# A change to a kernel

A Trainium2 kernel in Tile for eight cores. Each change is traced through the code before it is run; then its result is given, and at the end why.

## The inputs

From the reference program:

~~~python
D_MODEL = 1024
BATCH = 1
SEQ = 2048
DEPTH = 2
GRID_W = 64
CTX_LEN = 256
N_MIXERS = 2
N_A = (DEPTH + 1) // 2
N_B = DEPTH // 2
N_HEADS = 8
NOPE_DIM = 128
ROPE_DIM = 64
V_DIM = 128
Q_LORA = 384
KV_LORA = 256
ATTN_W = N_HEADS * V_DIM
MLA_IN = Q_LORA + KV_LORA + ROPE_DIM + ATTN_W
ROPE_BASE = 10000.0
Q_BLOCK = 128
CONV_W = D_MODEL
CONV_K = 31
CONV_PAD = CONV_K // 2
EPS = 1e-6
kernel_name = "hybrid_mla_conformer_prefix_dit"
_drawn_inputs = setup_float32
def setup_float32(seed: int = 0) -> dict:
    key = jax.random.key(0)
    ks = iter(jax.random.split(key, 32))
    f32 = jnp.float32
    def nrm(shape, scale):
        return jax.random.normal(next(ks), shape, f32) * scale
    d = D_MODEL
    return {
        "x": nrm((BATCH, SEQ, d), 1.0),
        "c": nrm((BATCH, d), 1.0),
        "ctx": nrm((BATCH, CTX_LEN, d), 1.0),
        "c_ctx": nrm((d,), 1.0),
        "w_mod": nrm((DEPTH, d, 3 * d), 0.3 * d ** -0.5),
        "b_mod": nrm((DEPTH, 3 * d), 0.01),
        "g_pre": 1.0 + nrm((DEPTH, d), 0.02),
        "g_post": 1.0 + nrm((DEPTH, d), 0.02),
        "mla_w_in": nrm((N_A, d, MLA_IN), d ** -0.5),
        "mla_g_q": 1.0 + nrm((N_A, Q_LORA), 0.02),
        "mla_w_uq": nrm((N_A, Q_LORA, N_HEADS * (NOPE_DIM + ROPE_DIM)), Q_LORA ** -0.5),
        "mla_g_kv": 1.0 + nrm((N_A, KV_LORA), 0.02),
        "mla_w_ukv": nrm((N_A, KV_LORA, N_HEADS * (NOPE_DIM + V_DIM)), KV_LORA ** -0.5),
        "mla_w_o": nrm((N_A, ATTN_W, d), ATTN_W ** -0.5),
        "cv_w_in": nrm((N_B, d, 3 * CONV_W), d ** -0.5),
        "cv_w_dw": nrm((N_B, CONV_K, 1, CONV_W), CONV_K ** -0.5),
        "cv_b_dw": nrm((N_B, CONV_W), 0.01),
        "cv_g_ln": 1.0 + nrm((N_B, CONV_W), 0.02),
        "cv_b_ln": nrm((N_B, CONV_W), 0.01),
        "cv_w_o": nrm((N_B, CONV_W, d), CONV_W ** -0.5),
    }
def setup_float32(seed=0):
    import zlib
    import numpy as np
    out = dict(_drawn_inputs(seed))
    spreads = {}
    factors = {'ctx': 5.01,
     'c_ctx': 3.106,
     'b_mod': 3.262,
     'g_pre': 8.0,
     'g_post': 8.0,
     'mla_g_q': 8.0,
     'mla_g_kv': 8.0,
     'cv_b_dw': 46.778,
     'cv_g_ln': 35.909,
     'cv_b_ln': 64.0}
    for name, (base, spread) in spreads.items():
        noise = np.random.default_rng([zlib.crc32(name.encode()), seed]).standard_normal(out[name].shape)
        drawn = base * np.exp(spread * noise) if base else spread * noise
        out[name] = __import__('jax').numpy.asarray(drawn.astype(out[name].dtype))
    for name, factor in factors.items():
        out[name] = (out[name] * factor).astype(out[name].dtype)
    return out
def setup_inputs():
    return {k: jnp.asarray(v).astype(jnp.bfloat16) for k, v in setup_float32(0).items()}
~~~

## The kernel

This version passes the check below.

~~~python
import math
import numpy as np
import concourse.bass as bass
from concourse import mybir
ACT = mybir.ActivationFunctionType
ALU = mybir.AluOpType
AX = mybir.AxisListType
BF = mybir.dt.bfloat16
F16 = mybir.dt.float16
F32 = mybir.dt.float32
CORES = ("core_a", "core_b", "hbm")
GROUPS = [list(range(8))]
EPS = 1e-6
NT = 320
def input_shard_spec():
    return {
        "ctx": (None, CORES, None),
        "w_mod": (None, None, CORES),
        "b_mod": (None, CORES),
        "mla_w_uq": (None, None, CORES),
        "mla_w_ukv": (None, None, CORES),
    }
def _rope_tables():
    half = 32
    freqs = (1.0 / (10000.0 ** (np.arange(0, half, 2, dtype=np.float32) / half))).astype(np.float32)
    t = np.arange(2048)
    rows = (t // 64).astype(np.float32)
    cols = (t % 64).astype(np.float32)
    ar = rows[None, :] * freqs[:, None]
    ac = cols[None, :] * freqs[:, None]
    cos = np.concatenate([np.cos(ar), np.cos(ar), np.cos(ac), np.cos(ac)], 0)
    sin = np.concatenate([-np.sin(ar), np.sin(ar), -np.sin(ac), np.sin(ac)], 0)
    return np.concatenate([cos, sin], 0).astype(np.float16)
def kernel(tc, ins, outs):
    nc = tc.nc
    tq_np = _rope_tables()
    tk_np = np.zeros((8, 128, 288), np.float16)
    for r in range(8):
        tk_np[r, :, 0:256] = tq_np[:, 256 * r:256 * r + 256]
        tk_np[r, 0:64, 256:288] = 1.0
    mask_np = np.ones((8, 128, 32), np.float16)
    mask_np[0, :, 0:16] = 0.0
    mask_np[7, :, 16:32] = 0.0
    e_np = (np.arange(128)[:, None] % 64 == np.arange(128)[None, :] % 64).astype(np.float16)
    i32_np = (0.5 * (np.arange(128)[:, None] % 32 == np.arange(32)[None, :])).astype(np.float16)
    eye_np = np.eye(128, dtype=np.float16)
    tq_d = nc.inline_tensor((tq_np.astype(np.float32) / math.sqrt(192.0)).astype(np.float16), name="ropeq")
    tk_d = nc.inline_tensor(tk_np, name="ropek")
    mask_d = nc.inline_tensor(mask_np, name="halomask")
    e_d = nc.inline_tensor(e_np, name="foldmat")
    i32_d = nc.inline_tensor(i32_np, name="eyestack")
    eye_d = nc.inline_tensor(eye_np, name="eye16")
    u_dram = nc.dram_tensor("u_scratch", [1024, 288], F16, kind="Internal")
    wd_dram = nc.dram_tensor("wd_scratch", [1024, 32], BF, kind="Internal")
    pool_cm = tc.sbuf_pool(name="sb", bufs=1)
    psum_cm = tc.psum_pool(name="ps", bufs=1)
    with pool_cm as sb, psum_cm as ps:
        cur = [0]
        def alloc(shape, dt, name, at=None):
            n = mybir.dt.size(dt)
            for s in shape[1:]:
                n *= s
            n = (n + 31) // 32 * 32
            if at is None:
                off = cur[0]
                cur[0] += n
            else:
                off = at[0]
                at[0] += n
            return sb.tile(shape, dt, name=name, offset=off)
        banks = [ps.tile([128, 512], F32, name=f"bank{i}") for i in range(8)]
        ident = alloc([128, 128], F16, "ident")
        identb = alloc([128, 128], BF, "identb")
        ones = alloc([128, 128], BF, "ones")
        emat = alloc([128, 128], F16, "emat")
        i32m = alloc([128, 32], F16, "i32m")
        maskt = alloc([128, 32], F16, "maskt")
        eps = alloc([128, 1], F32, "eps")
        vecs = alloc([128, 56], F32, "vecs")
        mall0 = alloc([128, 8, 6], F32, "mall0")
        mall1 = alloc([128, 8, 4], F32, "mall1")
        msend0 = alloc([128, 6], F32, "msend0")
        msend1 = alloc([128, 4], F32, "msend1")
        coef = alloc([128, 64], F32, "coef")
        gp1 = alloc([1, 1024], BF, "gp1")
        gg1bc = alloc([128, 1024], F16, "gg1bc")
        xT = alloc([128, 8, NT], BF, "xT")
        sg = alloc([128, 8, 288], F16, "sg")
        wo = alloc([128, 8, 1024], BF, "wo")
        cwo = alloc([128, 8, 1024], BF, "cwo")
        r_x = [cur[0] - 16384]
        xin2 = alloc([128, 3, 1024], BF, "xin2", r_x)
        wc = alloc([128, 256, 32], F16, "wc")
        osend = alloc([128, 8, 288], F16, "osend")
        ot = alloc([128, 8, 288], F16, "ot")
        small = alloc([128, 64], F32, "small")
        sxx = alloc([128, 288], F32, "sxx")
        r1 = [cur[0]]
        win = alloc([128, 8, 704], BF, "win", r1)
        wm0 = alloc([128, 8, 384], BF, "wm0", r1)
        wm1 = alloc([128, 8, 384], BF, "wm1", r1)
        wkr = alloc([128, 8, 128], BF, "wkr", r1)
        r1b = [cur[0]]
        cwin = alloc([128, 8, 2048], BF, "cwin", r1b)
        r1g = [max(r1[0], r1b[0])]
        r1h = [r1g[0]]
        wing = alloc([128, 8, 1024], BF, "wing", r1g)
        cwing = alloc([128, 8, 1024], BF, "cwing", r1h)
        r1_end = r1g[0]
        r2_start = r1_end
        r2 = [r2_start]
        kvall = alloc([128, 3, 8, 288], F16, "kvall", r2)
        cqall = alloc([128, 3, 8, 256], F16, "cqall", r2)
        h = alloc([128, 8, NT], F16, "h", r2)
        wd = alloc([32, 1024], BF, "wd", r2)
        wdT = alloc([128, 8, 32], BF, "wdT", r2)
        wv = alloc([128, 8, 4, 8], BF, "wv", r2)
        r2f = [r2[0]]
        xin = alloc([128, 3, 1024], BF, "xin", r2f)
        vrow = alloc([56, 128], BF, "vrow", r2f)
        xn = alloc([128, 3, 1024], F16, "xn", r2f)
        cvec = alloc([128, 2, 8], BF, "cvec", r2f)
        csil = alloc([128, 8, 2], F16, "csil", r2f)
        csig = alloc([128, 2, 8], F32, "csig", r2f)
        bmt = alloc([1, 2, 384], BF, "bmt", r2f)
        rs0 = alloc([128, NT], F16, "rs0", r2f)
        lnt = alloc([128, NT], F32, "lnt", r2f)
        lsq = alloc([128, 5, 288], BF, "lsq", r2f)
        rsq = alloc([128, 2, 288], F16, "rsq", r2f)
        kvsend = alloc([128, 3, 288], F16, "kvsend", r2f)
        cqsend = alloc([128, 3, 256], F16, "cqsend", r2f)
        tk = alloc([128, 288], F16, "tk", r2f)
        abk = alloc([128, 288], F16, "abk", r2f)
        r2b = [r2[0]]
        ab = alloc([128, 512], F16, "ab", r2b)
        pt_ = [alloc([128, 2304], F16, f"p{i}", r2b) for i in range(2)]
        ptr = [alloc([128, 18, 128], F16, f"ptr{i}", r2b) for i in range(3)]
        on = [alloc([128, 128], F16, f"on{i}", r2b) for i in range(2)]
        mx = [alloc([128, 8], F32, f"mx{i}", r2b) for i in range(4)]
        r2a = [max(r2f[0], r2b[0])]
        uq = alloc([128, 3, 256], BF, "uq", r2a)
        ukv = alloc([128, 2, 256], BF, "ukv", r2a)
        qn = alloc([128, 2048], F16, "qn", r2a)
        qr = alloc([128, 2048], F16, "qr", r2a)
        kn = alloc([128, 2304], F16, "kn", r2a)
        v = alloc([128, 18, 129], F16, "v", r2a)
        tq = alloc([128, 2048], F16, "tq", r2a)
        r2c = [r2_start]
        og = alloc([128, 8, 288], F16, "og", r2c)
        yg = alloc([128, 8, 288], F16, "yg", r2c)
        ysq = alloc([128, 4, 288], BF, "ysq", r2c)
        yg2 = alloc([128, 4, 288], BF, "yg2", r2c)
        xy = alloc([128, 4, 288], BF, "xy", r2c)
        x1 = alloc([128, 8, 288], F16, "x1", r2c)
        h1 = alloc([128, 8, 288], F16, "h1", r2c)
        rsy = alloc([128, 288], F16, "rsy", r2c)
        rs1 = alloc([128, 288], F16, "rs1", r2c)
        lny = alloc([128, 288], F32, "lny", r2c)
        s1t = alloc([128, 288], F32, "s1t", r2c)
        x1tok = alloc([128, 2, 1024], F16, "x1tok", r2c)
        usb = alloc([128, 8, 288], F16, "usb", r2c)
        usig = alloc([128, 2, 288], F16, "usig", r2c)
        ush = alloc([128, 3, 4, 264], F16, "ush", r2c)
        gs = alloc([128, 8, 256], F16, "gs", r2c)
        cT = alloc([128, 8, 256], F16, "cT", r2c)
        csq = alloc([128, 8, 256], BF, "csq", r2c)
        mu = alloc([128, 256], F32, "mu", r2c)
        mu16 = alloc([128, 256], F16, "mu16", r2c)
        var = alloc([128, 256], F32, "var", r2c)
        rl = alloc([128, 256], F16, "rl", r2c)
        z = alloc([128, 8, 256], F16, "z", r2c)
        dg = alloc([128, 8, 128], BF, "dg", r2c)
        yf = alloc([128, 2, 1024], F16, "yf", r2c)
        outsb = alloc([128, 2, 1024], BF, "outsb", r2c)
        r2d = [r1[0] * 0 + cur[0]]
        every = [alloc([128, 8, 1024], BF, f"every{t}", r2d) for t in range(2)]
        E_ = mybir.EngineType
        order_cm = tc.manual_schedule(engines={E_.PE, E_.DVE, E_.Activation, E_.SP, E_.Pool})
        with order_cm:
            pid = nc.sync.partition_id()
            xd = ins["x"][0]
            nc.scalar.preload_act_table_set("silu_and_others")
            nc.sync.dma_start(out=xin[:, 0, :], in_=xd[bass.ds(pid * 256, 128), :])
            nc.sync.dma_start(out=xin[:, 1, :], in_=xd[bass.ds(pid * 256 + 128, 128), :])
            nc.scalar.dma_start(out=cvec[:, 0, :], in_=ins["c"][0].rearrange("(p k) -> p k", p=128))
            nc.scalar.dma_start(out=cvec[:, 1, :], in_=ins["c_ctx"].rearrange("(p k) -> p k", p=128))
            nc.scalar.dma_start(out=xin[32:64, 2, :], in_=ins["ctx"][0])
            nc.sync.dma_start(out=xin[0:16, 2, :], in_=xd[bass.ds((pid * 256 + 2032) % 2048, 16), :])
            nc.sync.dma_start(out=xin[16:32, 2, :], in_=xd[bass.ds((pid * 256 + 256) % 2048, 16), :])
            nc.sync.dma_start(out=wm0[:], in_=ins["w_mod"][0].rearrange("(p k) n -> p k n", p=128))
            nc.scalar.dma_start(out=ident[:], in_=eye_d[:, :])
            nc.gpsimd.dma_start(out=vrow[0:8, :], in_=ins["g_pre"][0].rearrange("(k n) -> k n", n=128))
            nc.gpsimd.dma_start(out=bmt[:], in_=ins["b_mod"][:, :].unsqueeze(0))
            for i, ap in enumerate([ins["g_pre"][1], ins["g_post"][0], ins["cv_b_dw"][0], ins["cv_g_ln"][0], ins["cv_b_ln"][0]]):
                nc.gpsimd.dma_start(out=vrow[8 * i + 8:8 * i + 16, :], in_=ap.rearrange("(k n) -> k n", n=128))
            nc.gpsimd.dma_start(out=vrow[48:51, :], in_=ins["mla_g_q"][0].rearrange("(k n) -> k n", n=128))
            nc.gpsimd.dma_start(out=vrow[51:53, :], in_=ins["mla_g_kv"][0].rearrange("(k n) -> k n", n=128))
            nc.vector.memset(ones[:], 1.0)
            nc.vector.memset(eps[:], EPS)
            nc.vector.memset(small[:, 0:3], 1024.0)
            nc.vector.memset(v[:, :, 128:129], 1.0)
            nc.vector.memset(wdT[:], 0.0)
            nc.vector.memset(osend[:, 0, 0:16], 0.0)
            nc.vector.memset(osend[:, 7, 16:32], 0.0)
            w = ins["mla_w_in"][0].rearrange("(k p) n -> p k n", p=128)
            nc.sync.dma_start(out=win[:, 0:4, :], in_=w[:, 0:4, 0:704])
            nc.sync.dma_start(out=tk[:], in_=tk_d[bass.ds(pid, 1), :, :].rearrange("o p n -> p (o n)"))
            nc.sync.dma_start(out=emat[:], in_=e_d[:, :])
            nc.scalar.activation(csil[:].rearrange("p k s -> p s k"), cvec[:], ACT.Silu)
            nc.scalar.preload_act_table_set("natural_log_exp_and_others")
            mps = banks[7]
            def modulation(l, wm, ns):
                for i in range(3):
                    o = mps[:, i * 2:i * 2 + ns]
                    for k in range(8):
                        nc.tensor.matmul(o, lhsT=wm[:, k, 128 * i:128 * i + 128], rhs=csil[:, k, 0:ns], start=k == 0, stop=False)
                    nc.tensor.matmul(o, lhsT=bmt[0:1, l, 128 * i:128 * i + 128], rhs=ones[0:1, 0:ns], start=False, stop=True)
            def gather(dst, src, pattern):
                with tc.collective(replica_groups=GROUPS, shared_outs=[dst], sems=1) as cc:
                    (recv,) = cc.sems
                    inc = cc.remote_dma_broadcast_einops(dst, src, remote_sem=recv, repeat=pattern)
                    cc.wait_inc(recv, inc, acquire=[dst])
            def rstd(out, src, tmp, n):
                nc.scalar.activation(tmp, src, ACT.Ln, bias=eps[0:tmp.shape[0], :], scale=1.0 / n)
                nc.scalar.activation(out, tmp, ACT.Exp, scale=-0.5)
            nc.scalar.activation(xn[:, 0, :].bitcast(BF), xin[:, 0, :], ACT.Square, accum_out=small[:, 0:1])
            nc.vector.tensor_copy(identb[:], ident[:])
            nc.vector.tensor_tensor_reduce(xn[:, 1, :].bitcast(BF), xin[:, 1, :], xin[:, 1, :], 1.0, 0.0, ALU.mult, ALU.add, small[:, 1:2])
            nc.scalar.activation(xn[0:64, 2, :].bitcast(BF), xin[0:64, 2, :], ACT.Square, accum_out=small[0:64, 2:3])
            rstd(small[:, 8:11], small[:, 0:3], small[:, 4:7], 1024)
            modulation(0, wm0, 2)
            nc.vector.tensor_copy(msend0[:], mps[:, 0:6])
            for t in range(3):
                np_ = 128 if t < 2 else 64
                nc.vector.tensor_scalar(xn[0:np_, t, :], xin[0:np_, t, :], small[0:np_, 8 + t:9 + t], None, op0=ALU.mult)
            gather(mall0[:], msend0[:], "R p f -> S p R f")
            nc.gpsimd.memset(win[0:1, 4, 0:1], 0.0)
            nc.sync.dma_start(out=win[:, 4:8, :], in_=w[:, 4:8, 0:704])
            nc.sync.dma_start(out=uq[:, :, 0:192], in_=ins["mla_w_uq"][0].rearrange("(k p) n -> p k n", p=128))
            nc.sync.dma_start(out=ukv[:], in_=ins["mla_w_ukv"][0].rearrange("(k p) n -> p k n", p=128))
            nc.sync.dma_start(out=wing[:, :, 0:512], in_=w[:, :, 704:1216])
            nc.sync.dma_start(out=tq[:], in_=tq_d[:, :])
            vps = banks[6][:].bitcast(BF)
            nc.tensor.transpose(vps[:, 0:8], vrow[0:8, :], identb[0:8, 0:8])
            nc.vector.tensor_copy(vecs[:, 0:8], vps[:, 0:8])
            G_PRE0, G_PRE1, G_POST0, B_DW, G_LN, B_LN = (vecs[:, 8 * i:8 * i + 8] for i in range(6))
            g_q = vecs[:, 48:51]
            g_kv = vecs[:, 51:53]
            m0 = mall0[:].rearrange("p r (i s) -> p (r i) s", s=2)
            a_x, a_c, gg0, a1 = (coef[:, 8 * i:8 * i + 8] for i in range(4))
            nc.vector.scalar_tensor_tensor(a_x, m0[:, 8:16, 0], 1.0, G_PRE0, op0=ALU.add, op1=ALU.mult)
            nc.vector.scalar_tensor_tensor(a_c, m0[:, 8:16, 1], 1.0, G_PRE0, op0=ALU.add, op1=ALU.mult)
            side = banks[4][:].bitcast(F16)[:, 0:512].rearrange("p (k n) -> p k n", n=64)
            for k in range(8):
                ks = slice(128 * k, 128 * k + 128)
                nc.tensor.transpose(side[:, k, :], xn[0:64, 2, ks], ident[0:64, 0:64])
            for k in range(8):
                bk = banks[k % 4][:].bitcast(F16)
                ks = slice(128 * k, 128 * k + 128)
                nc.tensor.transpose(bk[:, 0:128], xn[:, 0, ks], ident[:])
                nc.tensor.transpose(bk[:, 128:256], xn[:, 1, ks], ident[:])
                nc.vector.tensor_scalar(h[:, k, 32:288], bk[:, 0:256], a_x[:, k:k + 1], m0[:, k, 0:1], op0=ALU.mult, op1=ALU.add)
                nc.scalar.activation(h[:, k, 288:320], side[:, k, 32:64], ACT.Identity, bias=m0[:, k, 1:2], scale=a_c[:, k:k + 1])
            nc.vector.tensor_tensor(h[:, :, 0:32], side[:, :, 0:32], a_x.unsqueeze(2).to_broadcast([128, 8, 32]), op=ALU.mult)
            nc.vector.tensor_tensor(h[:, :, 0:32], h[:, :, 0:32], m0[:, 0:8, 0].unsqueeze(2).to_broadcast([128, 8, 32]), op=ALU.add)
            def rotate(eng, wt, s0, d0):
                src = wt[:, :, s0:s0 + 64].rearrange("p k (a b i) -> p k a b i", a=2, b=2)
                dst = wt[:, :, d0:d0 + 64].rearrange("p k (a b i) -> p k a b i", a=2, b=2)
                return src, dst
            nc.vector.tensor_copy(wkr[:, :, 0:64], win[:, :, 640:704])
            src = win[:, :, 640:704].rearrange("p k (a b i) -> p k a b i", a=2, b=2)
            dst = wkr[:, :, 64:128].rearrange("p k (a b i) -> p k a b i", a=2, b=2)
            for b in range(2):
                nc.vector.tensor_copy(dst[:, :, :, b, :], src[:, :, :, 1 - b, :])
            kvps = [banks[6][:, 0:288], banks[5][:, 0:288]]
            krps = banks[4][:, 0:288]
            sk = banks[7][:, 0:288]
            cqps = [banks[1][:, 0:256], banks[1][:, 256:512], banks[2][:, 0:256]]
            for k in range(8):
                for j in range(2):
                    nc.tensor.matmul(kvps[j], lhsT=win[:, k, 384 + 128 * j:512 + 128 * j], rhs=h[:, k, 32:320], start=k == 0, stop=k == 7)
            for j in range(2):
                nc.scalar.activation(lsq[:, j, :], kvps[j], ACT.Square)
            for k in range(8):
                nc.tensor.matmul(krps, lhsT=wkr[:, k, :], rhs=h[:, k, 32:320], start=k == 0, stop=k == 7)
            for j in range(2):
                nc.tensor.matmul(sk, lhsT=ones[:], rhs=lsq[:, j, :], start=j == 0, stop=j == 1)
            nc.vector.tensor_tensor(abk[:], krps, tk[:], op=ALU.mult)
            rstd(rsq[:, 0, :], sk, lnt[:, 0:288], 256)
            vps = banks[3][:].bitcast(BF)
            nc.tensor.transpose(vps[:, 608:661], vrow[0:53, :], identb[0:53, 0:53])
            nc.vector.tensor_copy(vecs[:, 8:53], vps[:, 616:661])
            for j in range(2):
                nc.vector.scalar_tensor_tensor(kvsend[:, j, :], kvps[j], g_kv[:, j:j + 1], rsq[:, 0, :], op0=ALU.mult, op1=ALU.mult)
            nc.tensor.matmul(banks[0][:, 0:288], lhsT=emat[:], rhs=abk[:], start=True, stop=True)
            nc.scalar.copy(kvsend[:, 2, :], banks[0][:, 0:288])
            gather(kvall[:], kvsend[:], "R p c f -> S p c R f")
            for j in range(3):
                for k in range(8):
                    nc.tensor.matmul(cqps[j], lhsT=win[:, k, 128 * j:128 * j + 128], rhs=h[:, k, 32:288], start=k == 0, stop=k == 7)
                nc.scalar.activation(lsq[:, 2 + j, 0:256], cqps[j], ACT.Square)
            sq_ = banks[3][:, 0:256]
            def gate_mm(m):
                gp = banks[4 + m % 4][:, 0:288]
                for k in range(8):
                    nc.tensor.matmul(gp, lhsT=wing[:, k, 128 * m:128 * m + 128], rhs=h[:, k, 0:288], start=k == 0, stop=k == 7)
                return gp
            def gate_act(m):
                nc.scalar.activation(sg[:, m, :], banks[4 + m % 4][:, 0:288], ACT.Silu)
            gate_mm(0)
            for j in range(3):
                nc.tensor.matmul(sq_, lhsT=ones[:], rhs=lsq[:, 2 + j, 0:256], start=j == 0, stop=j == 2)
            rstd(rsq[:, 1, 0:256], sq_, lnt[:, 0:256], 384)
            for j in range(3):
                nc.vector.scalar_tensor_tensor(cqsend[:, j, :], cqps[j], g_q[:, j:j + 1], rsq[:, 1, 0:256], op0=ALU.mult, op1=ALU.mult)
            src = uq[:, :, 128:192].rearrange("p k (a b i) -> p k a b i", a=2, b=2)
            dst = uq[:, :, 192:256].rearrange("p k (a b i) -> p k a b i", a=2, b=2)
            gather(cqall[:], cqsend[:], "R p c f -> S p c R f")
            for ap in [wm1[0:1, 0, 0:1], wing[0:1, 0, 512:513]]:
                nc.gpsimd.memset(ap, 0.0)
            for b in range(2):
                nc.vector.tensor_copy(dst[:, :, :, b, :], src[:, :, :, 1 - b, :])
            nc.sync.dma_start(out=wm1[:], in_=ins["w_mod"][1].rearrange("(p k) n -> p k n", p=128))
            nc.sync.dma_start(out=wing[:, :, 512:1024], in_=w[:, :, 1216:1728])
            nc.sync.dma_start(out=i32m[:], in_=i32_d[:, :])
            nc.sync.dma_start(out=wd[0:31, :], in_=ins["cv_w_dw"][0, :, 0, :])
            nc.sync.dma_start(out=gp1[:], in_=ins["g_post"][1:2, :])
            nc.sync.dma_start(out=maskt[:], in_=mask_d[bass.ds(pid, 1), :, :].rearrange("o p n -> p (o n)"))
            for m in range(1, 4):
                gate_mm(m)
                gate_act(m - 1)
            gate_act(3)
            nc.scalar.preload_act_table_set("natural_log_exp_and_others")
            nc.vector.tensor_tensor(gg0, m0[:, 16:24, 0], G_POST0, op=ALU.mult)
            SC = 1.0 / math.sqrt(192.0)
            kv_f = kvall[:].rearrange("p c r f -> p c (r f)")
            cq_f = cqall[:].rearrange("p c r f -> p c (r f)")
            kchunks = [(0, 512), (512, 512), (1024, 512), (1536, 512), (2048, 256)]
            for i, (c0, n) in enumerate(kchunks):
                bk = banks[i % 4][:, 0:n]
                for c in range(2):
                    nc.tensor.matmul(bk, lhsT=ukv[:, c, 0:128], rhs=kv_f[:, c, c0:c0 + n], start=c == 0, stop=c == 1)
                nc.scalar.copy(kn[:, c0:c0 + n], bk)
            for i in range(5):
                bk = banks[4 + i % 4]
                nt_ = 4 if i < 4 else 2
                for j in range(nt_):
                    t0 = (4 * i + j) * 128
                    for c in range(2):
                        nc.tensor.matmul(bk[:, 128 * j:128 * j + 128], lhsT=kv_f[:, c, t0:t0 + 128], rhs=ukv[:, c, 128:256], start=c == 0, stop=c == 1)
                nc.vector.tensor_copy(v[:, 4 * i:4 * i + nt_, 0:128], bk[:, 0:128 * nt_].rearrange("p (t n) -> p t n", n=128))
            def queries(i, bks):
                c0 = 512 * i
                for c in range(3):
                    nc.tensor.matmul(bks[0][:], lhsT=uq[:, c, 0:128], rhs=cq_f[:, c, c0:c0 + 512], start=c == 0, stop=c == 2)
                nc.scalar.activation(qn[:, c0:c0 + 512], bks[0][:], ACT.Copy, scale=SC)
                for c in range(3):
                    nc.tensor.matmul(bks[1][:], lhsT=uq[:, c, 128:256], rhs=cq_f[:, c, c0:c0 + 512], start=c == 0, stop=c == 2)
                nc.vector.tensor_tensor(qr[:, c0:c0 + 512], bks[1][:], tq[:, c0:c0 + 512], op=ALU.mult)
            queries(0, [banks[5], banks[6]])
            kr = kv_f[:, 2, :]
            cw = ins["cv_w_in"][0].rearrange("(k p) n -> p k n", p=128)
            wow = ins["mla_w_o"][0].rearrange("(k p) n -> p k n", p=128)
            obank = banks[7]
            otp = obank[:].bitcast(F16)[:, 512:640]
            ring = [0]
            def chunk(i, j, use):
                c0, n = kchunks[j]
                bk = banks[ring[0] % 7]
                ring[0] += 1
                use.append(bk)
                qs = slice(128 * i, 128 * i + 128)
                nc.tensor.matmul(bk[:, 0:n], lhsT=qn[:, qs], rhs=kn[:, c0:c0 + n], start=True, stop=False)
                nc.tensor.matmul(bk[:, 0:n], lhsT=qr[:, qs], rhs=kr[:, c0:c0 + n], start=False, stop=True)
                nc.vector.reduce_max(mx[i % 4][:, j:j + 1], bk[:, 0:n], axis=AX.X)
            def values(i, c_lo, c_hi):
                pt = ptr[i % 3]
                for c in range(c_lo, c_hi):
                    nc.tensor.matmul(obank[:, 0:129], lhsT=pt[:, c, :], rhs=v[:, c, :], start=c == 0, stop=c == 17)
                if c_hi == 18:
                    m = mx[i % 4]
                    m = mx[i % 4]
                    nc.vector.reciprocal(m[:, 6:7], obank[:, 128:129])
                    nc.vector.tensor_scalar(on[i % 2][:], obank[:, 0:128], m[:, 6:7], None, op0=ALU.mult)
            def turn(t):
                nc.tensor.transpose(otp, on[t % 2][:], ident[:])
                r, o = t // 2, 32 + 128 * (t % 2)
                nc.vector.tensor_copy(osend[:, r, o:o + 128], otp)
                if t % 2 == 1 and r < 7:
                    nc.gpsimd.tensor_copy(osend[:, r + 1, 0:16], osend[:, r, 272:288])
                if t % 2 == 0 and r > 0:
                    nc.gpsimd.tensor_copy(osend[:, r - 1, 16:32], osend[:, r, 32:48])
            def head(i):
                use = []
                chunk(i, 0, use)
                chunk(i, 1, use)
                if i >= 3:
                    values(i - 3, 0, 9)
                chunk(i, 2, use)
                if i >= 3:
                    values(i - 3, 9, 18)
                chunk(i, 3, use)
                chunk(i, 4, use)
                m = mx[i % 4]
                nc.vector.tensor_reduce(m[:, 5:6], m[:, 0:5], AX.X, ALU.max, negate=True)
                if i >= 3:
                    turn(i - 3)
                return use
            def softmax(i, use):
                p = pt_[i % 2]
                for (c0, n), bk in zip(kchunks, use):
                    nc.scalar.activation(p[:, c0:c0 + n], bk[:, 0:n], ACT.Exp, bias=mx[i % 4][:, 5:6])
                if i < 15:
                    nc.sync.dma_start_transpose(out=ptr[i % 3][:], in_=p[:])
                    nc.sync.dma_start(out=cwin[:, i // 2, 1024 * (i % 2):1024 * (i % 2) + 1024], in_=cw[:, i // 2, 1024 * (i % 2):1024 * (i % 2) + 1024])
                    if i % 2 == 1:
                        nc.sync.dma_start(out=wo[:, i // 2, :], in_=wow[:, i // 2, :])
            def ring_pair():
                ring[0] += 2
                return [banks[(ring[0] - 2) % 7], banks[(ring[0] - 1) % 7]]
            def side_work():
                modulation(1, wm1, 1)
                nc.vector.tensor_copy(msend1[:, 0:3], mps[:, 0:6].rearrange("p (i s) -> p i s", s=2)[:, :, 0])
                nc.vector.memset(msend1[:, 3:4], 0.0)
                wps = obank[:].bitcast(BF)
                for m in range(8):
                    nc.tensor.transpose(wps[:, m * 32:m * 32 + 31], wd[0:31, 128 * m:128 * m + 128], identb[0:31, 0:31])
                nc.vector.tensor_copy(wdT[:, :, 0:31], wps[:, 0:256].rearrange("p (m t) -> p m t", t=32)[:, :, 0:31])
                nc.gpsimd.dma_start(out=wd_dram[:, :].rearrange("(m p) t -> p m t", p=128), in_=wdT[:])
                for s in range(4):
                    for g in range(4):
                        nc.gpsimd.dma_start(out=wv[32 * s:32 * s + 32, :, g, :], in_=wd_dram[:, 8 * s:8 * s + 8].rearrange("(m g c) j -> g c m j", g=4, c=32)[g])
                nc.gpsimd.tensor_tensor(
                    wc[:],
                    i32m[:].unsqueeze(1).to_broadcast([128, 256, 32]),
                    wv[:].rearrange("p m g j -> p (m g j)").unsqueeze(2).to_broadcast([128, 256, 32]),
                    op=ALU.mult,
                )
            for i in range(16):
                use = head(i)
                if i < 3:
                    queries(i + 1, ring_pair())
                if i == 1:
                    side_work()
                softmax(i, use)
            nc.sync.dma_start(out=cwin[:, 7, 1024:2048], in_=cw[:, 7, 1024:2048])
            nc.sync.dma_start(out=wo[:, 7, :], in_=wow[:, 7, :])
            nc.sync.dma_start(out=xin2[:, 0:2, :], in_=xd[bass.ds(pid * 256, 256), :].rearrange("(t p) n -> p t n", p=128))
            nc.sync.dma_start(out=xin2[0:16, 2, :], in_=xd[bass.ds((pid * 256 + 2032) % 2048, 16), :])
            nc.sync.dma_start(out=xin2[16:32, 2, :], in_=xd[bass.ds((pid * 256 + 256) % 2048, 16), :])
            def flip(j):
                c0, n = kchunks[j]
                bk = banks[ring[0] % 7][:].bitcast(F16)
                ring[0] += 1
                for c in range(n // 128):
                    nc.tensor.transpose(bk[:, 128 * c:128 * c + 128], pt_[1][:, c0 + 128 * c:c0 + 128 * c + 128], ident[:])
                nc.vector.tensor_copy(ptr[15 % 3][:, c0 // 128:(c0 + n) // 128, :], bk[:, 0:n].rearrange("p (c q) -> p c q", q=128))
            def gate_late(m):
                gp = banks[ring[0] % 7][:, 0:288]
                ring[0] += 1
                for k in range(8):
                    nc.tensor.matmul(gp, lhsT=wing[:, k, 128 * m:128 * m + 128], rhs=h[:, k, 0:288], start=k == 0, stop=k == 7)
                nc.scalar.activation(sg[:, m, :], gp, ACT.Silu)
            values(13, 0, 18)
            flip(0)
            turn(13)
            flip(1)
            gate_late(4)
            flip(2)
            flip(3)
            flip(4)
            values(14, 0, 18)
            turn(14)
            values(15, 0, 18)
            gate_late(5)
            turn(15)
            gate_late(6)
            gate_late(7)
            nc.scalar.preload_act_table_set("natural_log_exp_and_others")
            for t in range(3):
                np_ = 128 if t < 2 else 32
                xb = banks[t][:].bitcast(BF)
                for k in range(8):
                    nc.tensor.transpose(xb[:, k * np_:(k + 1) * np_], xin2[0:np_, t, 128 * k:128 * k + 128], identb[0:np_, 0:np_])
                pv = xb[:, 0:8 * np_].rearrange("p (k n) -> p k n", k=8)
                if t < 2:
                    nc.vector.tensor_copy(xT[:, :, 32 + 128 * t:160 + 128 * t], pv)
                else:
                    nc.vector.tensor_copy(xT[:, :, 0:32], pv)
            sq8 = pt_[0][:].bitcast(BF).rearrange("p (k n) -> p k n", k=8)
            for k in range(8):
                nc.scalar.activation(sq8[:, k, :], xT[:, k, 0:288], ACT.Square)
                nc.tensor.matmul(banks[3][:, 0:288], lhsT=ones[:], rhs=sq8[:, k, :], start=k == 0, stop=k == 7)
            nc.vector.tensor_copy(sxx[:], banks[3][:, 0:288])
            with tc.collective(replica_groups=GROUPS, shared_outs=[ot[:], mall1[:]], sems=2) as cc:
                ra, rb = cc.sems
                ia = cc.remote_dma_broadcast_einops(ot[:], osend[:], remote_sem=ra, rearrange="R p S f -> S p R f")
                ib = cc.remote_dma_broadcast_einops(mall1[:], msend1[:], remote_sem=rb, repeat="R p f -> S p R f")
                cc.wait_inc(ra, ia, acquire=[ot[:]])
                cc.wait_inc(rb, ib, acquire=[mall1[:]])
            nc.gpsimd.memset(cwing[0:1, 0, 0:1], 0.0)
            nc.gpsimd.memset(cwo[0:1, 0, 0:1], 0.0)
            nc.sync.dma_start(out=cwing[:], in_=cw[:, :, 2048:3072])
            nc.sync.dma_start(out=cwo[:], in_=ins["cv_w_o"][0].rearrange("(k p) n -> p k n", p=128))
            for k in range(8):
                nc.vector.tensor_tensor(og[:, k, :], ot[:, k, :], sg[:, k, :], op=ALU.mult)
            sy, sxy, syy = (banks[i][:, 0:288] for i in (5, 6, 7))
            def y_mm(ms, k):
                for m in ms:
                    nc.tensor.matmul(banks[m % 5][:, 0:288], lhsT=wo[:, k, 128 * m:128 * m + 128], rhs=og[:, k, :], start=k == 0, stop=k == 7)
            def y_out(m):
                yp = banks[m % 5][:, 0:288]
                nc.scalar.activation(ysq[:, m % 4, :], yp, ACT.Square)
                nc.vector.tensor_scalar(yg[:, m, :], yp, gg0[:, m:m + 1], None, op0=ALU.mult)
                nc.scalar.activation(yg2[:, m % 4, :], yg[:, m, :], ACT.Square)
                nc.vector.tensor_tensor(xy[:, m % 4, :], yg[:, m, :], xT[:, m, 0:288], op=ALU.mult)
            def y_sum(m):
                for o, t in ((sy, ysq), (sxy, xy), (syy, yg2)):
                    nc.tensor.matmul(o, lhsT=ones[:], rhs=t[:, m % 4, :], start=m == 0, stop=m == 7)
            for k in range(8):
                y_mm((0, 1, 2), k)
            for m in range(3):
                y_out(m)
            for m in range(3, 8):
                for k in range(8):
                    y_mm((m,), k)
                y_out(m)
                y_sum(m - 3)
            for m in range(5, 8):
                y_sum(m)
            rstd(rsy[:], sy, lny[:], 1024)
            m1 = mall1[:, :, 0:3]
            m1c = coef[:, 40:64]
            nc.vector.tensor_copy(m1c.rearrange("p (r i) -> p r i", i=3), m1)
            nc.vector.scalar_tensor_tensor(a1, m1c[:, 8:16], 1.0, G_PRE1, op0=ALU.add, op1=ALU.mult)
            gcol = m1c[:, 16:24]
            for k in range(8):
                nc.gpsimd.tensor_scalar(dg[:, k, :], identb[:], gcol[:, k:k + 1], None, op0=ALU.mult)
            nc.vector.tensor_tensor(s1t[:], syy, rsy[:], op=ALU.mult)
            nc.vector.scalar_tensor_tensor(s1t[:], sxy, 2.0, s1t[:], op0=ALU.mult, op1=ALU.add)
            nc.vector.tensor_tensor(s1t[:], s1t[:], rsy[:], op=ALU.mult)
            nc.vector.tensor_tensor(s1t[:], s1t[:], sxx[:], op=ALU.add)
            nc.vector.tensor_scalar(s1t[:], s1t[:], 0.0, None, op0=ALU.max)
            rstd(rs1[:], s1t[:], lny[:], 1024)
            nc.scalar.preload_act_table_set("silu_and_others")
            def x1_step(k):
                nc.vector.tensor_tensor(yg[:, k, :], yg[:, k, :], rsy[:], op=ALU.mult)
                nc.vector.tensor_tensor(x1[:, k, :], yg[:, k, :], xT[:, k, 0:288], op=ALU.add)
            def h1_step(k):
                nc.vector.tensor_tensor(og[:, k, :], x1[:, k, :], rs1[:], op=ALU.mult)
                nc.vector.tensor_scalar(h1[:, k, :], og[:, k, :], a1[:, k:k + 1], m1c[:, k:k + 1], op0=ALU.mult, op1=ALU.add)
                nc.gpsimd.tensor_tensor(h1[:, k, 0:32], h1[:, k, 0:32], maskt[:], op=ALU.mult)
            for k in range(3):
                x1_step(k)
            for k in range(8):
                h1_step(k)
                if k < 5:
                    x1_step(k + 3)
            for k in range(8):
                nc.tensor.matmul(banks[6 + k // 4][:, 128 * (k % 4):128 * (k % 4) + 128], lhsT=ones[:], rhs=dg[:, k, :], start=True, stop=True)
            for i in range(2):
                nc.tensor.matmul(banks[4 + i][:], lhsT=ones[0:1, :], rhs=gp1[0:1, 512 * i:512 * i + 512], start=True, stop=True)
                nc.scalar.copy(gg1bc[:, 512 * i:512 * i + 512], banks[6 + i][:])
            def ba_mm(m, k):
                nc.tensor.matmul(banks[2 * (m % 2)][:, 0:288], lhsT=cwin[:, k, 1024 + 128 * m:1152 + 128 * m], rhs=h1[:, k, :], start=k == 0, stop=k == 7)
                nc.tensor.matmul(banks[2 * (m % 2) + 1][:, 0:288], lhsT=cwin[:, k, 128 * m:128 * m + 128], rhs=h1[:, k, :], start=k == 0, stop=k == 7)
            def ba_out(m):
                b1 = banks[2 * (m % 2)][:, 0:288]
                b0 = banks[2 * (m % 2) + 1][:, 0:288]
                th = usig[:, m % 2, :]
                nc.scalar.activation(th, b1, ACT.Tanh, scale=0.5)
                nc.vector.scalar_tensor_tensor(usb[:, m, 16:272], th[:, 32:288], 1.0, b0[:, 32:288], op0=ALU.add, op1=ALU.mult)
                nc.vector.scalar_tensor_tensor(usb[:, m, 0:16], th[:, 0:16], 1.0, b0[:, 0:16], op0=ALU.add, op1=ALU.mult)
                nc.vector.scalar_tensor_tensor(usb[:, m, 272:288], th[:, 16:32], 1.0, b0[:, 16:32], op0=ALU.add, op1=ALU.mult)
                dr = u_dram[128 * m:128 * m + 128, :]
                nc.sync.dma_start(out=dr, in_=usb[:, m, :])
                for s in range(4):
                    nc.sync.dma_start(out=ush[32 * s:32 * s + 32, m % 3, :, 0:263], in_=dr.rearrange("(g c) n -> c g n", c=32)[:, :, 8 * s + 1:8 * s + 264])
            def conv(m):
                cp = banks[4][:, 0:256]
                for j in range(8):
                    for g in range(4):
                        nc.tensor.matmul(cp[32 * g:32 * g + 32, :], lhsT=wc[:, (m * 4 + g) * 8 + j, :], rhs=ush[:, m % 3, g, j:j + 256], start=j == 0, stop=j == 7, tile_position=(0, 32 * g))
                nc.scalar.activation(cT[:, m, :], cp, ACT.Identity, bias=B_DW[:, m:m + 1])
                nc.scalar.activation(csq[:, m, :], cp, ACT.Square, bias=B_DW[:, m:m + 1])
            def ln_sum(m):
                nc.tensor.matmul(banks[6][:, 0:256], lhsT=ones[:], rhs=cT[:, m, :], start=m == 0, stop=m == 7)
                nc.tensor.matmul(banks[7][:, 0:256], lhsT=ones[:], rhs=csq[:, m, :], start=m == 0, stop=m == 7)
            def g_mm(m):
                b2 = banks[m % 4][:, 0:256]
                for k in range(8):
                    nc.tensor.matmul(b2, lhsT=cwing[:, k, 128 * m:128 * m + 128], rhs=h1[:, k, 32:288], start=k == 0, stop=k == 7)
            def g_out(m):
                nc.scalar.activation(gs[:, m, :], banks[m % 4][:, 0:256], ACT.Silu)
            for k in range(8):
                ba_mm(0, k)
                ba_mm(1, k)
            ba_out(0)
            ba_out(1)
            for i in range(2):
                nc.vector.tensor_tensor(gg1bc[:, 512 * i:512 * i + 512], banks[4 + i][:], gg1bc[:, 512 * i:512 * i + 512], op=ALU.mult)
            for t in range(2):
                tp = banks[5][:].bitcast(F16)
                for k in range(8):
                    nc.tensor.transpose(tp[:, 128 * k:128 * k + 128], x1[:, k, 32 + 128 * t:160 + 128 * t], ident[:])
                nc.vector.tensor_copy(x1tok[:, t, :], tp)
            for m in range(2, 8):
                for k in range(8):
                    ba_mm(m, k)
                ba_out(m)
                conv(m - 2)
                if m >= 3:
                    ln_sum(m - 3)
            g_mm(0)
            g_mm(1)
            g_out(0)
            g_out(1)
            ln_sum(5)
            conv(6)
            g_mm(2)
            g_mm(3)
            g_out(2)
            g_out(3)
            ln_sum(6)
            nc.scalar.preload_act_table_set("natural_log_exp_and_others")
            conv(7)
            g_mm(4)
            ln_sum(7)
            for m in range(5, 8):
                g_mm(m)
            nc.vector.tensor_scalar(mu[:], banks[6][:, 0:256], 1.0 / 1024, None, op0=ALU.mult)
            nc.vector.tensor_tensor(var[:], mu[:], mu[:], op=ALU.mult)
            nc.vector.scalar_tensor_tensor(var[:], banks[7][:, 0:256], 1.0 / 1024, var[:], op0=ALU.mult, op1=ALU.subtract)
            nc.vector.tensor_scalar(var[:], var[:], 0.0, None, op0=ALU.max)
            nc.scalar.activation(var[:], var[:], ACT.Ln, bias=eps[:])
            nc.scalar.activation(rl[:], var[:], ACT.Exp, scale=-0.5)
            nc.vector.tensor_copy(mu16[:], mu[:])
            for m in range(8):
                nc.vector.tensor_tensor(cT[:, m, :], cT[:, m, :], mu16[:], op=ALU.subtract)
            for m in range(4, 8):
                g_out(m)
            for m in range(8):
                nc.vector.tensor_tensor(cT[:, m, :], cT[:, m, :], rl[:], op=ALU.mult)
                nc.scalar.activation(z[:, m, :], cT[:, m, :], ACT.Silu, bias=B_LN[:, m:m + 1], scale=G_LN[:, m:m + 1])
                if m >= 1:
                    nc.vector.tensor_tensor(z[:, m - 1, :], z[:, m - 1, :], gs[:, m - 1, :], op=ALU.mult)
            nc.vector.tensor_tensor(z[:, 7, :], z[:, 7, :], gs[:, 7, :], op=ALU.mult)
            nc.scalar.preload_act_table_set("natural_log_exp_and_others")
            for t in range(2):
                for k in range(8):
                    for i in range(2):
                        nc.tensor.matmul(banks[4 + 2 * t + i][:], lhsT=z[:, k, 128 * t:128 * t + 128], rhs=cwo[:, k, 512 * i:512 * i + 512], start=k == 0, stop=k == 7)
            for t in range(2):
                st = small[:, 16 + 8 * t:24 + 8 * t]
                for i in range(2):
                    nc.scalar.activation(yf[:, t, 512 * i:512 * i + 512].bitcast(BF), banks[4 + 2 * t + i][:], ACT.Square, accum_out=st[:, i:i + 1])
                nc.vector.tensor_tensor(st[:, 2:3], st[:, 0:1], st[:, 1:2], op=ALU.add)
                rstd(st[:, 3:4], st[:, 2:3], st[:, 4:5], 1024)
                for i in range(2):
                    sl = slice(512 * i, 512 * i + 512)
                    nc.vector.scalar_tensor_tensor(yf[:, t, sl], banks[4 + 2 * t + i][:], st[:, 3:4], gg1bc[:, sl], op0=ALU.mult, op1=ALU.mult)
                    nc.vector.tensor_tensor(outsb[:, t, sl], yf[:, t, sl], x1tok[:, t, sl], op=ALU.add)
                gather(every[t][:], outsb[:, t, :], "R p f -> S p R f")
                nc.sync.dma_start(out=outs[0][0].rearrange("(r t p) f -> p r t f", p=128, t=2)[:, :, t, :], in_=every[t][:])
~~~

## The check

Each version is built for the chip and then run in the instruction-level simulator with its race detector on. The run must end, and the outputs must be finite and agree with the reference within bounds. A version can fail by a data race, a semaphore race, a deadlock, NaN or inf, wrong values, a read of memory that it has not written, or a refusal by the build. The simulator fills memory that was never written with NaN and refuses most reads of bytes that still belong to an earlier tile. Tile gives a tile its slot at its first write; tiles of one tag take their slots in the order in which the code first writes them, while other ready work may be reordered; a deadlock over slots is found when the kernel is built. The race detector takes semaphore waits and drains, with what follows from them, as order. Queue order serves between TensorE's matmuls and transposes, except in the row-tile case below; on another engine it does not order a compute instruction's write after an earlier compute instruction's read, whatever the distance. It also counts as data races, when nothing orders them, two engines on one PSUM bank and 32-partition quadrant, reads included; two matmuls from different row tiles of one tiling mode into one bank and quadrant; and two Pool instructions in which different Q7 cores both read or both write the same 16 partitions, the cores being counted from each operand's start partition. A wait on an engine's compute instruction covers its earlier compute instructions. Most reads of SBUF or PSUM bytes last written under another tensor's name are refused, padding included.

## Change 1, to the kernel above

~~~diff
--- before.py
+++ after.py
@@ -2,6 +2,8 @@
 import numpy as np
 import concourse.bass as bass
 from concourse import mybir
+from concourse.libnrt import PhysicalAddress
+from concourse.replica_groups import get_dma_mask_from_physical, logical_to_physical_core_id
 ACT = mybir.ActivationFunctionType
 ALU = mybir.AluOpType
 AX = mybir.AxisListType
@@ -20,6 +22,8 @@
         "mla_w_uq": (None, None, CORES),
         "mla_w_ukv": (None, None, CORES),
     }
+def phys_of(logical, node):
+    return PhysicalAddress.from_phys(logical_to_physical_core_id(logical, node), node_id=node)
 def _rope_tables():
     half = 32
     freqs = (1.0 / (10000.0 ** (np.arange(0, half, 2, dtype=np.float32) / half))).astype(np.float32)
@@ -650,15 +654,32 @@
                 for k in range(8):
                     for i in range(2):
                         nc.tensor.matmul(banks[4 + 2 * t + i][:], lhsT=z[:, k, 128 * t:128 * t + 128], rhs=cwo[:, k, 512 * i:512 * i + 512], start=k == 0, stop=k == 7)
-            for t in range(2):
-                st = small[:, 16 + 8 * t:24 + 8 * t]
-                for i in range(2):
-                    nc.scalar.activation(yf[:, t, 512 * i:512 * i + 512].bitcast(BF), banks[4 + 2 * t + i][:], ACT.Square, accum_out=st[:, i:i + 1])
-                nc.vector.tensor_tensor(st[:, 2:3], st[:, 0:1], st[:, 1:2], op=ALU.add)
-                rstd(st[:, 3:4], st[:, 2:3], st[:, 4:5], 1024)
-                for i in range(2):
-                    sl = slice(512 * i, 512 * i + 512)
-                    nc.vector.scalar_tensor_tensor(yf[:, t, sl], banks[4 + 2 * t + i][:], st[:, 3:4], gg1bc[:, sl], op0=ALU.mult, op1=ALU.mult)
-                    nc.vector.tensor_tensor(outsb[:, t, sl], yf[:, t, sl], x1tok[:, t, sl], op=ALU.add)
-                gather(every[t][:], outsb[:, t, :], "R p f -> S p R f")
-                nc.sync.dma_start(out=outs[0][0].rearrange("(r t p) f -> p r t f", p=128, t=2)[:, :, t, :], in_=every[t][:])
+            P2P = mybir.EngineType.Pool
+            with tc.collective(replica_groups=GROUPS, shared_outs=[every[0][:], every[1][:]], sems=2) as cc:
+                for t in range(2):
+                    st = small[:, 16 + 8 * t:24 + 8 * t]
+                    for i in range(2):
+                        nc.scalar.activation(yf[:, t, 512 * i:512 * i + 512].bitcast(BF), banks[4 + 2 * t + i][:], ACT.Square, accum_out=st[:, i:i + 1])
+                    nc.vector.tensor_tensor(st[:, 2:3], st[:, 0:1], st[:, 1:2], op=ALU.add)
+                    rstd(st[:, 3:4], st[:, 2:3], st[:, 4:5], 1024)
+                    for i in range(2):
+                        sl = slice(512 * i, 512 * i + 512)
+                        nc.vector.scalar_tensor_tensor(yf[:, t, sl], banks[4 + 2 * t + i][:], st[:, 3:4], gg1bc[:, sl], op0=ALU.mult, op1=ALU.mult)
+                        nc.vector.tensor_tensor(outsb[:, t, sl], yf[:, t, sl], x1tok[:, t, sl], op=ALU.add)
+                    for arm in tc.SwitchCoreId([P2P], n=128):
+                        rank = arm.logical % 8
+                        root = phys_of(arm.logical - rank, arm.node_id_4)
+                        cc.remote_dma(
+                            every[t][:, rank, :],
+                            outsb[:, t, :],
+                            remote_sem=cc.sems[t],
+                            pid=root.pnc,
+                            routing_id=root.rid,
+                            dma_engine_mask=get_dma_mask_from_physical(arm.pa.phys, root.phys),
+                        )
+                        if rank == 0:
+                            total = 0
+                            for r in range(8):
+                                total += bin(get_dma_mask_from_physical(phys_of(arm.logical + r, arm.node_id_4).phys, root.phys)).count("1")
+                            cc.wait_inc(cc.sems[t], total, acquire=[every[t][:]])
+                    nc.sync.dma_start(out=outs[0][0].rearrange("(r t p) f -> p r t f", p=128, t=2)[:, :, t, :], in_=every[t][:])
~~~

### Trace

1. Hunks in diff order.
 - Imports: `PhysicalAddress`, `get_dma_mask_from_physical`, `logical_to_physical_core_id`. No buffer.
 - `phys_of(logical, node)`: a helper that builds a physical address. No buffer.
 - Tail: the loop `for t in range(2)` moves inside one `tc.collective(..., shared_outs=[every[0][:], every[1][:]], sems=2)`. The arithmetic on `small`, `yf`, `outsb`, banks 4 to 7, `gg1bc` and `x1tok` is kept.
 - `gather(every[t][:], outsb[:, t, :], ...)` is removed. In its place is a Pool-only `tc.SwitchCoreId` with a `cc.remote_dma` of `outsb[:, t, :]` to `every[t][:, rank, :]`, and a `cc.wait_inc` under `if rank == 0`.
 - The output `nc.sync.dma_start` from `every[t][:]` is kept, with no condition on the rank.

2. Arithmetic kept. For t=0, banks 4 and 5 are squared into `yf[:, 0, :]` with sums in `small[:, 16]` and `small[:, 17]`; column 18 is the sum, column 20 the logarithm and column 19 the scale. For t=1 the columns are 24 to 28 and the banks 6 and 7. The lines match the old ones character for character apart from indentation. The operands and engines are unchanged, so nothing new arises here.

3. Destination layout. `every[t]` is `[128, 8, 1024]` in BF, 16384 bytes per partition. Sender `rank` writes 2048 bytes at offset 2048·rank: rank 0 at 0, rank 3 at 6144, rank 7 at 14336. The output pattern `"(r t p) f -> p r t f"` places slot r of `every[t]` at rows 256r + 128t + p, and core r computed x rows starting at `pid * 256`. Shapes agree, `[128, 1024]` to `[128, 1024]`. The slots of different senders do not overlap, so the data reaching the root would be in the right place.

4. Where does each send go? `rank = arm.logical % 8` and `root = phys_of(arm.logical - rank, arm.node_id_4)`. For logical 0 the root is 0; for logical 3 it is 0; for logical 7 it is 0. The call carries `pid=root.pnc` and `routing_id=root.rid`, a single destination. All eight senders therefore target one core. The old call was `remote_dma_broadcast_einops(..., "R p f -> S p R f")`, which filled `every[t]` on all eight cores. After the change, `every[t]` is filled on core 0 only.

5. Semaphore count on the root. `total` adds the number of set bits of the mask for r = 0 to 7, each mask computed from `phys_of(arm.logical + r, ...)` and the root. Since this runs when rank is 0, `arm.logical + r` runs over the eight cores of the group. Each sender uses `get_dma_mask_from_physical(arm.pa.phys, root.phys)`, the same function on the same pair, provided `arm.pa` and `phys_of(arm.logical, ...)` agree, which the lines do not print. If each engine in the mask posts one increment, the total is the full count, all eight senders included. The Trainium skill's page on DMA says the completion semaphore counts engines and that only the full count means the data has landed; whether a remote DMA's mask gives one increment per set bit lies in the builder. No mismatch is visible.

6. Could the two rounds share a semaphore? Round 0 uses `cc.sems[0]` and round 1 uses `cc.sems[1]`. An early sender of round 1 cannot fill the count of round 0. This closes on `remote_sem=cc.sems[t]`.

7. Sources of the sends. `outsb[:, t, :]` is written by `nc.vector.tensor_tensor(outsb[:, t, sl], ...)` for both halves before the Switch, and Pool reads it through a DMA. No later line writes `outsb`. Tile places the wait from DVE to Pool for a traced read. No failure is visible at that place.

8. May the root's `every` be overwritten while an older tile is still used? `r2d` starts at `cur[0]`, as do `r1` and `r1b`. `cwin` is `[128, 8, 2048]` BF, 32768 bytes, and `every[0]` and `every[1]` together are 32768 bytes, so they cover `cwin` exactly. The last reads of `cwin` are the `ba_mm` matmuls for m = 7, long before the tail. The collective names both tiles in `shared_outs`, as the old gathers did one at a time, and the compute of both rounds now follows its start. The destination protocol is the same kind as before; nothing printed shows a premature write.

9. Who writes `every[t]` on cores 1 to 7 before the kept output line? The question is decisive because `nc.sync.dma_start(out=outs[0][0]..., in_=every[t][:])` stands outside the arm loop and outside `if rank == 0`, so every core executes it.
 - Local writers: a search of the printed code gives none. No memset and no load goes to `every`.
 - Remote writers: by step 4, all sends have destination core 0.
 - Wait and acquire: `cc.wait_inc(cc.sems[t], total, acquire=[every[t][:]])` exists only in arms with rank 0.
 So on core 3, for example, the DMA reads 16384 bytes per partition that nothing has put there under the name `every0`.

10. What do those bytes hold on core 3? `softmax(i)` loads `cwin[:, i // 2, 1024 * (i % 2):...]` for i = 0 to 14, and the later line loads `cwin[:, 7, 1024:2048]`. For i=0 the piece covers bytes 0 to 2047, for i=7 bytes 14336 to 16383, for i=14 bytes 28672 to 30719, and the last line bytes 30720 to 32767. All 32768 bytes on all 128 partitions were last written under the name `cwin`. Slot 0 of `every[0]` is `cwin[:, 0, 0:1024]`; slot 7 of `every[1]` is `cwin[:, 7, 1024:2048]`. The read on core 3 is then a read of bytes last written under another tensor's name, which the check refuses.

11. Could `shared_outs` alone turn the bytes into `every`'s on a core that receives nothing? It declares the outputs of the collective; the declaration moves no data. If a declaration did count, core 3 would copy finite conv weights into its output, which would be wrong there, and only a comparison confined to core 0 could let it through. The text of the check does not state such a confinement.

12. Correction of scope for step 5: a wrong count would hurt core 0 only, and would need builder behaviour not printed. It ranks below step 9, which needs no special timing.

13. Weighing. Root layout, counts and semaphores close as far as the lines go. The certain fault is that seven of the eight cores run the output DMA from `every[0]`, and later `every[1]`, with no writer and no acquire, over bytes that belong to `cwin`. It is first met at t=0. The forecast is a refused read of another tile's bytes; the remaining chance of passing rests on the declaration being taken as a write and on core 0 alone being compared.

Verdict before the run: it reads memory that it has not written, or goes out of bounds (chance of passing: 23 in 100).

### Result

The version read memory that it had not written, or went out of bounds.

~~~text
concourse.bass_interp.WorkerFailure: Worker process crashed during simulation: 3 (exit code 1), 5 (exit code 1), 8 (exit code 1)
Worker 3 raised RuntimeError: Attempt to read data for sbuf tensor every0_206 (id: 101) accessed memory that's potentially conflicting with
- cwin_137 (line 74, id: 35)
(The other workers' errors are in this exception's `raised`, and on stderr.)
~~~

## Trying a fix

Steps 9 and 10 found it: worker 3 reads every0_206 while the bytes still belong to cwin_137. Only the rank 0 arm receives and acquires, so the output DMA can stand there, on Pool, the engine the Switch covers, for both rounds.

~~~diff
--- before.py
+++ after.py
@@ -683,3 +683,3 @@
                                 total += bin(get_dma_mask_from_physical(phys_of(arm.logical + r, arm.node_id_4).phys, root.phys)).count("1")
                             cc.wait_inc(cc.sems[t], total, acquire=[every[t][:]])
-                    nc.sync.dma_start(out=outs[0][0].rearrange("(r t p) f -> p r t f", p=128, t=2)[:, :, t, :], in_=every[t][:])
+                            nc.gpsimd.dma_start(out=outs[0][0].rearrange("(r t p) f -> p r t f", p=128, t=2)[:, :, t, :], in_=every[t][:])
~~~

With the read inside the rank 0 arm, it waits for that arm's own count, and no other core touches `every`. No space is added. On core 0 Pool may hold its second send until round 0 has landed, which no peer needs, so no cycle arises. The larger risk is that the check also compares the outputs of cores 1 to 7, which now stay unwritten; a wrong engine count in `total` could also show. Chance of passing: 66 in 100.

The patched version passed the check.

The pass confirms that the unconditional read was the fault and that the sends and totals hold in the simulator; the patched version was not run on a chip. It does not show whether the check compares the outputs of cores 1 to 7. The patch cures the fault. "no other core touches `every`" is false: the other seven send into the root's `every`.

## Why change 1 failed

The deciding rule is the check's: most reads of SBUF or PSUM bytes last written under another tensor's name are refused, this output DMA's read of `every[0]` among them. Before the change, the push broadcast filled `every[t]` on every core and each core acquired it. A reader after the Switch waits for the largest announced count, up to which the join pads the other arms, so those cores read instead of hanging. On a chip (not run) the failing version would have them copy conv weights into `outs[0][0]`; whether that harms depends on whether `outs` is shared or consulted per core, which is not printed.

The trace in hindsight. Step 9 decided it and holds: no local writer, all sends to one core, and an unconditional read. Step 10's bytes recount correctly. The message settles step 11's first doubt: `shared_outs` does not make unfilled bytes belong to `every`. The pass bears on the other: a write by the rank 0 core alone satisfies the check, but the run does not show whether only core 0 is compared or `outs` is shared. Step 5's per-engine count and step 8's premature-write question rested on builder behaviour not printed; the patched version keeps the same sends and totals, and passed.

To carry over. When a broadcast is replaced by sends to one root, check that every later read of the destination is also confined to the root or follows a write of those bytes on the reading core, since the other cores otherwise still hold whatever tensor last used those offsets.
